# A change to a kernel

A Trainium2 kernel in raw Bass. Each change is traced through the code before it is run; then its result is given, and at the end why.

## The inputs

From the reference program:

~~~python
D_MODEL = 2048
BATCH = 1
SEQ = 512
DEPTH = 1
MEM_LEN = 256
EPS = 1e-6
HG_HEADS = 6
HG_DK = 128
HG_DV = 128
HG_WIDTH = HG_HEADS * HG_DK
HG_CHUNK = 64
DIL_GROUPS = ((128, 1), (512, 4), (2048, 16))
DIL_HEADS_PER_GROUP = 4
DIL_HEADS = DIL_HEADS_PER_GROUP * len(DIL_GROUPS)
DIL_HEAD_DIM = 64
DIL_WIDTH = DIL_HEADS * DIL_HEAD_DIM
DIL_QBLOCK = 128
ALIBI_MAX = 8.0
MEM_HEADS = 4
MEM_HEAD_DIM = 128
MEM_WIDTH = MEM_HEADS * MEM_HEAD_DIM
N_BRANCH = 3
MIX_WIDTH = HG_WIDTH + DIL_WIDTH + MEM_WIDTH
N_IN = 5 * HG_WIDTH + 3 * DIL_WIDTH + MEM_WIDTH + N_BRANCH * D_MODEL
PEER_HEADS = 8
PEER_NKEYS = 128
PEER_N_EXPERTS = PEER_NKEYS * PEER_NKEYS
PEER_HALF = 128
PEER_QDIM = 2 * PEER_HALF
PEER_TOPK = 16
PEER_TBLOCK = 64
kernel_name = "hybrid_hgrn2_dilated_mem_peer_encoder"
_drawn_inputs = setup_inputs
def setup_inputs(seed: int = 0) -> dict:
    key = jax.random.key(seed)
    ks = jax.random.split(key, 20)
    f32 = jnp.float32
    def nrm(k, shape, scale):
        return jax.random.normal(k, shape, f32) * scale
    D = D_MODEL
    return {
        "x": nrm(ks[0], (BATCH, SEQ, D), 1.0),
        "mem": nrm(ks[1], (BATCH, MEM_LEN, D), 1.0),
        "g_mix": 1.0 + nrm(ks[2], (DEPTH, D), 0.02),
        "w_in": nrm(ks[3], (DEPTH, D, N_IN), D ** -0.5),
        "b_gate": nrm(ks[4], (DEPTH, N_BRANCH * D), 0.02),
        "lb_fwd_logits": nrm(ks[5], (DEPTH + 1, HG_WIDTH), 0.1),
        "lb_bwd_logits": nrm(ks[6], (DEPTH + 1, HG_WIDTH), 0.1),
        "g_hgrn": 1.0 + nrm(ks[7], (DEPTH, HG_DV), 0.02),
        "w_mem_kv": nrm(ks[8], (DEPTH, D, 2 * MEM_WIDTH), D ** -0.5),
        "g_mem": 1.0 + nrm(ks[9], (DEPTH, D), 0.02),
        "w_up": nrm(ks[10], (DEPTH, MIX_WIDTH, D), MIX_WIDTH ** -0.5),
        "w_out": nrm(ks[11], (DEPTH, D, D), D ** -0.5),
        "g_ffn": 1.0 + nrm(ks[12], (DEPTH, D), 0.02),
        "w_peer_q": nrm(ks[13], (DEPTH, D, PEER_HEADS * PEER_QDIM), D ** -0.5),
        "peer_sub_keys": nrm(ks[14], (DEPTH, 2, PEER_NKEYS, PEER_HALF), PEER_HALF ** -0.5),
        "peer_u": nrm(ks[15], (DEPTH, PEER_N_EXPERTS, D), D ** -0.5),
        "peer_v": nrm(ks[16], (DEPTH, PEER_N_EXPERTS, D), 0.5),
        "g_final": 1.0 + nrm(ks[17], (D,), 0.02),
    }
def setup_inputs(seed=0):
    import zlib
    import numpy as np
    out = dict(_drawn_inputs(seed))
    spreads = {}
    factors = {'b_gate': 5.08, 'g_hgrn': 14.327, 'g_mem': 7.655, 'g_final': 7.988, 'g_ffn': 3.147}
    for name, (base, spread) in spreads.items():
        noise = np.random.default_rng([zlib.crc32(name.encode()), seed]).standard_normal(out[name].shape)
        drawn = base * np.exp(spread * noise) if base else spread * noise
        out[name] = __import__('jax').numpy.asarray(drawn.astype(out[name].dtype))
    for name, factor in factors.items():
        out[name] = (out[name] * factor).astype(out[name].dtype)
    return out
~~~

## The kernel

This version passes the check below. Parts that the changes do not touch are left out, as marked.

~~~python
from contextlib import ExitStack
import concourse.bass as bass
from concourse import mybir
ALU = mybir.AluOpType
ACT = mybir.ActivationFunctionType
F32 = mybir.dt.float32
F32R = mybir.dt.float32r
U32 = mybir.dt.uint32
I32 = mybir.dt.int32
AX_X = mybir.AxisListType.X
P = 128
D = 2048
KT = D // P
T = 512
TT = T // P
# ... lines 16 to 18 left out
HG = 6
DIL_G = 3
DIL_S = 2
MH = 4
PH = 8
TOPK = 16
NK = 128
LEVELS = [64, 32, 16, 8, 4, 2, 1]
HT = 8
HW = HT * P
DMW = T + 3 * P
# ... lines 30 to 39 left out
N_GATE = 3 * KT
# ... lines 41 to 51 left out
TD = T - P
TG = TD // P
# ... lines 54 to 58 left out
PAIRS_FROM = U_1 + U_2 + 2
PAIRS = (NK - PAIRS_FROM) // 2
SEVEN = ["11", "s2", "12", "s3", "s1", "22", "s4"]
TH = T // 2
assert PAIRS % 4 == 0 and 2 * PAIRS_FROM % 4 == 0
# ... lines 64 to 66 left out
C_ID, C_ONE, C_DM = 0, P, 2 * P
# ... lines 68 to 79 left out
    def __init__(self, sem, names, base=0):
        self.sem, self.names, self.n = sem, list(names), len(names)
# ... lines 82 to 88 left out
    def at(self, name, it=0):
        return it * self.n + (self.base + self.where[name])
    def wait(self, eng, name, it=0):
# ... lines 92 to 103 left out
def mem_names():
# ... lines 105 to 113 left out
    dve += steps(("mx", "nm"), 0) + steps(("mx", "nm"), 1) + steps(("rc", "sp"), 0)
    for k, (h, tt) in enumerate(u):
        dve += steps(("rc", "sp"), k + 1) + [f"ev{h}{tt}"] + ([f"ov{h - 1}"] if h and tt == 0 else [])
# ... lines 117 to 130 left out
SCATTERS = [(tt, TOPK * h + k) for h in range(PH) for tt in range(TG) for k in range(TOPK)]
# ... lines 132 to 134 left out
def dil_names():
# ... lines 136 to 138 left out
    def weights(q):
        return [f"{s}{q}" for s in ("zs", "z", "rz", "w")] + [f"sp{q}{g}" for g in range(3)]
# ... lines 141 to 176 left out
def encoder_block_kernel(nc, x_t, mem_t, const, level_mask, params, sub_keys_t,
                         w_kv, w_in, w_up, w_out, w_pq, w_u, w_v, out_t):
    ctx = ExitStack()
    with ctx:
        def sb(name, shape, dt=F32):
            return ctx.enter_context(nc.sbuf_tensor(name, shape, dt))
        def sem(name):
            return ctx.enter_context(nc.semaphore(name))
# ... lines 185 to 188 left out
        res_dram = dram("residual_scratch", [KT, P, T])
        act_dram = dram("gelu_scratch", [NK, P, T])
        gates_dram = dram("gate_matrix_scratch", [NK, P, TD])
# ... lines 192 to 195 left out
        xhi = sb("x_hi", [P, KT, T], F32R)
        xlo = sb("x_lo", [P, KT, T], F32R)
# ... lines 198 to 215 left out
        psum = ctx.enter_context(nc.psum_tensor("banks", [P, 8, T], F32))
        bank = [psum[:, b] for b in range(8)]
        y_sparse = psum[:, 4:8].rearrange("p a b -> p (a b)")
# ... lines 219 to 246 left out
        sub_keys_in = sem("sub_keys_in")
        acc2_free = sem("acc2_free")
        score_done = sem("score_done")
        score_saved = sem("score_saved")
        gate_exp = sem("gate_exp")
        gate_soft = sem("gate_soft")
        zeros_made = sem("zeros_made")
        gates_zeroed = sem("gate_matrix_zeroed")
        gates_added = [sem(f"gates_added{t}") for t in range(TG)]
        gelu_out = [sem(f"gelu_out{b}") for b in range(2)]
        residual_in = sem("residual_in")
        gates_read = [sem(f"gate_matrix_in{b}") for b in range(2)]
        gelu_in = [sem(f"gelu_in{b}") for b in range(4)]
        hid_product = sem("hid_product")
        hid_hi = sem("hid_hi")
        hid_lo = sem("hid_lo")
        y_added = sem("y_added")
        result_out = sem("result_out")
        v_moved = [sem(f"v_moved{b}") for b in range(4)]
        sparse_index = sem("sparse_index")
        act_in = [sem(f"act_in{b}") for b in range(P // HID_BLOCK)]
# ... lines 268 to 276 left out
        pair_lo = sem("pair_lo")
        pair_done = sem("pair_product_done")
# ... lines 279 to 339 left out
        mhi = xlo[:, :, 0:MEM]
        mlo = xlo[:, :, MEM:2 * MEM]
# ... lines 342 to 394 left out
        sel = a(3, TT, P)
# ... lines 396 to 398 left out
        tab = cst[:, C_DM:C_DM + 3 * DMW]
        i16 = tab[:, 0:128].bitcast(U32).rearrange("p (a b c) -> p a b c", a=TT, b=2)
        i16f = tab[:, 128:256].rearrange("p (a b c) -> p a b c", a=TT, b=2)
        best = tab[:, 256:320].rearrange("p (a b) -> p a b", a=TT)
        pos = tab[:, 320:384].bitcast(U32).rearrange("p (a b) -> p a b", a=TT)
        phi = tab[:, 384:448].bitcast(U32).rearrange("p (a b) -> p a b", a=TT)
        plo = tab[:, 448:512].bitcast(U32).rearrange("p (a b) -> p a b", a=TT)
        phif = tab[:, 512:576].rearrange("p (a b) -> p a b", a=TT)
        plof = tab[:, 576:640].rearrange("p (a b) -> p a b", a=TT)
        bsum = tab[:, 768:800]
        brcp = tab[:, 800:832]
        skt = tab[:, 1024:1024 + 2 * NK].rearrange("p (a b) -> p a b", a=2)
# ... lines 411 to 414 left out
        for n in ("t2", "t1", "t4"):
            operand_t[n] = [nc.alloc_sbuf_tensor_at(f"{n}_{part}", [P, HT, TH], F32R,
                                                    offset=arena_at + 4 * (a.at + k * HT * TH))
                            for k, part in enumerate(("hi", "lo"))]
            summed_t[n] = [a(HT, TH) for _ in range(2)]
        z75 = carve(a.at + TG * T, 2, TH)
        sums = {n: v.rearrange("p a b -> p (a b)").rearrange("p (k e) -> p k e", e=P) for n, v in
                (("s2", early_a[:]), ("s3", early_b[:, 0:2]), ("s1", early_b[:, 4:6]))}
        sums["s4"] = sums["s2"]
# ... lines 424 to 435 stand in the diff
        per_token = [tab[:, 4 * TD + P * k:4 * TD + P * k + P] for k in range(5)]
        v_index, act_index = (per_token[k].bitcast(U32) for k in range(2))
        gate_sparse, act_sparse, hid_sparse = per_token[2:5]
        gate_index = tab[:, 4 * TD + 5 * P:4 * TD + (5 + TG) * P].bitcast(U32).rearrange("p (a b) -> p a b", a=TG)
        gate_place = sw.rearrange("p a b c -> p (a b c)")[:, 0:TG * P].rearrange("p (a b) -> p a b", a=TG)
        mxs = small[:, 0:8]
        rms = [small[:, 24 + TT * r:24 + TT * r + TT] for r in range(4)]
        one_over_d, epsilon = small[:, 74:75], small[:, 75:76]
        dsl = small[:, 8:14]
        dmx, dnm, ddd, ded, dsum = ([small[:, 80 + 32 * u + 4 * k:83 + 32 * u + 4 * k] for u in range(2)]
                                    for k in range(5))
        dzs, dw = (small[:, 16 + 4 * k:19 + 4 * k] for k in range(2))
        dmm, dz, drz = (small[:, 44 + k:45 + k] for k in range(3))
        hpar = small[:, 56:60]
        hdec = small[:, 60:68].rearrange("p (d t) -> p d t", d=2)
# ... lines 451 to 456 stand in the diff
        def operand_number(i, u, name):
            return 28 * i + (7 * u + SEVEN.index(name) + 1)
        def operand_slot(u, name):
            return (7 * u + SEVEN.index(name)) % 4
        def operand_source(name):
            return raw[raw_of[name]][:] if name in raw_of else sums[name]
        dil_tiles = mix_dram[0:HG].rearrange("(g s) p t -> s p g t", s=2)
        block = ctx.enter_context(nc.Block())
        @block.sync
        def _(sp):
            def stream(w, first):
                skip = 4 if first == 0 else 0
                for s in range(skip):
                    sp.dma_start(raw[s][:], w[s]).then_inc(w_loaded[s], 16)
                with sp.Fori(skip // 4, w.shape[0] // 4) as i:
                    for s in range(4):
                        sp.wait_ge(w_lo_made, 4 * i + (first + s - 3))
                        sp.dma_start(raw[s][:], w[4 * i + s]).then_inc(w_loaded[s], 16)
            zeros = early_b[:].rearrange("p a b -> p (a b)").rearrange("p (j t) -> p j t", j=HT)
            row_pieces = v_rows.rearrange("(jb jl i) (kt d) -> jb kt i jl d", jl=HT, i=P, d=P)
            def stream_and_move(w, first, pieces):
                for n in range(w.shape[0]):
                    s = n % 4
                    sp.wait_ge(w_lo_made, first + n - 3)
                    sp.dma_start(raw[s][:], w[n]).then_inc(w_loaded[s], 16)
                    if w is w_in and n in range(24, 40):
                        sp.wait_ge(zeros_made, 1)
                        sp.dma_start(gates_dram[HT * (n - 24):HT * (n - 23)].rearrange("j p t -> p j t"), zeros)\
                            .then_inc(gates_zeroed, 16)
                    if n < len(pieces):
                        q = pieces[n]
                        if q >= 4:
                            sp.wait_ge(v_moved[q % 4], 16 * (q // 4))
                        sp.dma_start(row_pieces[q // KT, q % KT], w_v[q]).then_inc(v_moved[q % 4], 16)
            def load_pair(i):
                def load(name, half):
                    sp.dma_start(raw[raw_of[name]][:], w_u[4 * i + (2 * PAIRS_FROM + half)])\
                        .then_inc(w_loaded[raw_of[name]], 16)
                if isinstance(i, int) and i == 0:
                    for s, name in enumerate(("11", "12", "21", "22")):
                        sp.wait_ge(w_lo_made, 2 * (C_U + PAIRS_FROM) + s - 3)
                        load(name, s)
                else:
                    sp.wait_ge(pair_sum, 4 * i + 3)
                    load("11", 0)
                    load("21", 2)
                    sp.wait_ge(pair_sum, 4 * i + 4)
                    load("12", 1)
                    sp.wait_ge(pair_lo, 7 * i + 6)
                    load("22", 3)
# ... lines 507 to 519 stand in the diff
                        sp.dma_start(raw[s][:], w[4 * i + s]).then_inc(w_loaded[s], 16)
            m = p = 0
            for w in (w_kv, w_in, w_up, w_out, w_pq):
                if any(w is x for x in (w_in, w_up, w_out)):
                    count = min(w.shape[0], 2 * NK - p)
                    stream_and_move(w, m, range(p, p + count))
                    p += count
                else:
# ... lines 528 to 532 left out
            with sp.Fori(1, PAIRS) as i:
# ... lines 534 to 536 left out
        def _(pool):
            def low_halves(first, end):
                with pool.Fori(first // 4, end // 4) as i:
                    for s in range(4):
                        pool.wait_ge(w_hi_made, 4 * i + (s + 1))
                        nc.gpsimd.tensor_tensor(wlo[s][:], raw[s][:], whi[s][:], ALU.subtract).then_inc(w_lo_made, 1)
            def odd_tiles(r, src, his, lows):
                for k in range(1, KT, 2):
                    norm[r][0].wait(pool, f"hi{k}")
                    odd_low[r].done(nc.gpsimd.tensor_tensor(lows[:, k], src[:, k], his[:, k], ALU.subtract), f"lo{k}")
# ... lines 547 to 550 left out
            odd_tiles(2, y, xhi, xlo)
            low_halves(2 * C_PQ + 4, 2 * (C_U + PAIRS_FROM))
            gate_values = gates_dram.rearrange("j i (t o) -> (j i t) o", o=1)
            def add_gate(tt, e):
# ... lines 555 to 557 left out
                if e % TOPK == 0 and e:
                    pool.wait_ge(gates_added[tt], 16 * e)
                nc.gpsimd.indirect_dma_start(gate_values, bass.IndirectOffsetOnAxis(gate_index[:, tt, e:e + 1], 0),
                                             sel[:, 2, tt, e:e + 1], None, compute_op=ALU.add)\
                    .then_inc(gates_added[tt], 16)
# ... lines 563 to 583 left out
            for q in range(2 * NK):
                m = 2 * C_V + 4 + q
                if m < HALVES:
                    pool.wait_ge(w_hi_made, m + 1)
                    nc.gpsimd.tensor_tensor(wlo[m % 4][:], raw[m % 4][:], whi[m % 4][:], ALU.subtract)\
# ... lines 589 to 592 left out
        def _(act):
            A = nc.scalar
            def round_half(q, s, first=False):
# ... lines 596 to 598 left out
                A.activation(whi[s][:], raw[s][:], ACT.Copy).then_inc(w_hi_made, 1)
            def ahead(n, i, per, part):
                m = 2 * n + 4 + part
# ... lines 602 to 633 left out
            def norm_hi(r, src, k, out):
                norm[r][1].wait(act, f"xn{k}")
                norm[r][0].done(A.activation(out, src, ACT.Copy), f"hi{k}")
# ... lines 637 to 653 left out
            for c in range(N_KV):
# ... lines 655 to 658 left out
                A.activation(kvm[:, c], acc[c % 2][:, 0:MEM], ACT.Copy).then_inc(acc_free, 1)
# ... lines 660 to 665 left out
                if c >= 4:
                    for k in range(4 * c - 16, 4 * c - 12):
                        norm_hi(1, src_x[:, k], k, xhi[:, k])
            norm[1][1].wait(act, f"lo{KT - 1}")
            with act.Fori(0, N_MQ // 2) as i:
                for u in range(2):
                    ahead(C_MQ + u, i, 2, 0)
                    chunk_ready(C_MQ + u, i, 2)
                    A.activation(qm[:, 2 * i + u], acc[u][:], ACT.Copy).then_inc(acc_free, 1)
                    ahead(C_MQ + u, i, 2, 1)
            def gate_chunk_out(n, i, per, b, waited):
                act.wait_ge(gate_out[b], waited + 16)
                A.activation(gst[:, b], acc[n % 2][:], ACT.Copy).then_inc(acc_free, 1)
# ... lines 679 to 702 left out
            for i in range(DIL_S):
# ... lines 704 to 712 left out
                for c in range(N_DIL):
# ... lines 714 to 720 left out
                    A.activation(in_order(qkv[:, c // 3, c % 3]), by_class(acc[n % 2]), ACT.Copy,
# ... lines 722 to 725 left out
                for q in range(len(TRIPLES)):
                    for g in range(1, 3):
                        dp.wait(act, f"pt{q}2", i)
                        da.done(A.activation(ptd[:, q % 2, TT - 1 + g], dil_turned(g), ACT.Copy), f"ev{q}{g}")
# ... lines 730 to 749 left out
            def hg_head(p, v, last=False):
# ... lines 751 to 753 left out
                for c in range(N_HGC - 1):
# ... lines 755 to 758 left out
                    if c == 0:
                        hd.wait_iterations(act, i)
                        A.activation(hq, a_[:], ACT.Copy).then_inc(acc_free, 1)
                    elif c == 1:
                        A.activation(hv, a_[:], ACT.Copy).then_inc(acc_free, 1)
# ... lines 764 to 770 left out
                for x in range(2 * N_HG_GATES + 2):
                    n = first + N_HGC - 1 + x // 2
                    final = last and x == 2 * N_HG_GATES + 1
# ... lines 774 to 776 left out
                    if x == 1:
                        chunk_ready(n, p, per)
                        A.activation(hgt, acc[n % 2][:], ACT.Copy)
# ... lines 780 to 803 left out
                    if x == 12:
                        hp.wait(act, "o", i)
                        hd.wait(act, "sb0", i)
                        if last:
# ... lines 808 to 821 left out
                if not last:
# ... lines 823 to 826 left out
            def mix_high(k):
# ... lines 828 to 831 left out
                A.activation(xhi[:, k], mix_tile(k), ACT.Copy).then_inc(mix_hi, 1)
# ... lines 833 to 844 left out
            def merge_tile(u, i, last):
                if not last:
# ... lines 847 to 853 left out
                if not last:
# ... lines 855 to 862 left out
            for k in range(KT):
# ... lines 864 to 866 left out
                A.activation(xhi[:, k], merged[:, k], ACT.Copy).then_inc(merged_hi, 1)
                if k == 1:
                    ahead(C_UP + 1, E2, 2, 1)
            def out_tile(u, i, last):
                if not last:
# ... lines 872 to 877 left out
                act.dma_start(res_dram[2 * i + u], y[:, 2 * i + u]).then_inc(residual_out, 16)
# ... lines 879 to 887 left out
            for k in range(KT):
                norm_hi(2, y[:, k], k, xhi[:, k])
            norm[2][1].wait(act, f"lo{KT - 2}")
            odd_low[2].wait(act, f"lo{KT - 1}")
            def save_scores(u, i):
                act.wait_ge(score_done, 2 * i + (u + 1))
                A.activation(scores[:, :, 2 * i + u], bank[2 + u][:].rearrange("p (a b) -> p a b", a=TT), ACT.Copy)\
                    .then_inc(score_saved, 1)
            def query_chunk(u, i):
                chunk_ready(C_PQ + u, i, 2)
                A.activation(qpt[:, u], acc[u][:], ACT.Copy).then_inc(acc2_free, 1)
# ... lines 899 to 933 left out
            A.activation(sel[:, 2], sel[:, 2], ACT.Exp).then_inc(gate_exp, 1)
            expert_chunks(U_1, U_2)
            def operand_hi(i, u, name):
# ... lines 937 to 941 left out
                if isinstance(n, int) and n <= 4:
                    act.wait_ge(half_done, 2 * (C_U + PAIRS_FROM) + n - 4)
                else:
                    act.wait_ge(pair_done, n - 4)
                A.activation(whi[operand_slot(u, name)][:], operand_source(name), ACT.Copy).then_inc(pair_hi, 1)
# ... lines 947 to 956 left out
            def quarter_sums_hi():
                for k, n in enumerate(("t1", "t2", "t4")):
                    act.wait_ge(t_step, T_READY[k])
                    A.activation(operand_t[n][0][:], summed_t[n][1], ACT.Copy).then_inc(t_hi, 1)
            def third_sum_hi():
                act.wait_ge(half_done, 2 * (C_U + PAIRS_FROM) - 1)
                for k in range(2):
                    A.activation(xhi[:, 4 * k:4 * k + 4, TH:T], t3_parts[k], ACT.Copy).then_inc(t_hi, 1)
            quarter_sums_hi()
            last_chunk_ahead(PAIRS_FROM - 2, ("11", "s2"))
            last_chunk_ahead(PAIRS_FROM - 1, ("12", "s3"), third_sum_hi)
            def load_gates(s, r):
                act.dma_start(gsb[:, r], gates_dram[bass.ds(8 * s + 4 * r, 4)].rearrange("j p t -> p j t"))\
                    .then_inc(gates_read[r], 16)
            def load_gelu(s, k):
# ... lines 972 to 978 stand in the diff
                    load_gelu((k + 4) // 8, (k + 4) % 8)
            def value_hi(s):
# ... lines 981 to 989 stand in the diff
                def result(j):
                    act.wait_ge(pair_out, 16 * i + (4 * (u + 1) + j))
# ... lines 992 to 1017 stand in the diff
                        act.wait_ge(hid_product, k + 1)
                        load_gelu(0, k + 4)
# ... lines 1020 to 1039 stand in the diff
                gelu(eg.rearrange("p a b -> p (a b)")[:, TH:3 * TH], eg.rearrange("p a b -> p (a b)")[:, TH:3 * TH])
# ... lines 1041 to 1053 stand in the diff
            for r in range(2):
                load_gates(1, r)
            for b in range(2):
                act.wait_ge(gelu_out[b], 16 * (NK // 2) + 16)
            def sub_block(s, par, prepare, more):
                for x in range(KT):
                    if prepare and x in PREPARED_AT:
                        k = PREPARED_AT.index(x)
                        hidden(s + 1, k, 1 - par)
                        if k < 4:
                            load_gelu(s + 1, k + 4)
                        elif more:
                            load_gelu(s + 2, k - 4)
                        if more and k % 4 == 3:
                            load_gates(s + 2, k // 4)
                    m = 2 * C_V + KT * par + x + 4
                    if isinstance(s, int) and s == 15:
                        if x == 0:
                            act.wait_ge(rows_added, P)
                            for c in range(4):
                                A.activation(saved[:, T * c:T * c + T], bank[4 + c], ACT.Copy).then_inc(sparse_saved, 1)
# ... lines 1075 to 1077 left out
                        square_tile(3, yv, x, T)
                    elif isinstance(s, int):
# ... lines 1080 to 1090 left out
            for k in range(0, KT, 2):
                norm[3][1].wait(act, f"xn{k + 1}")
                act.dma_start(out_t[k:k + 2].rearrange("k p t -> p k t"), yv[:, k:k + 2]).then_inc(result_out, 16)
            act.wait_ge(result_out, 16 * (KT // 2))
        @block.vector
        def _(dve):
# ... lines 1097 to 1103 left out
            dve.sem_inc(pair_lo, 7)
# ... lines 1105 to 1132 left out
            for d in range(2):
                for l in range(2):
                    link(V.tensor_tensor(sh[:, d, l], lgt[:, d, l], mx[:, d], ALU.subtract))
            def norm_rest(r, src, width, gcol, his=None, lows=None):
# ... lines 1137 to 1142 left out
                def lo(k):
                    na_.wait(dve, f"hi{k}")
                    nd_.done(V.tensor_tensor(lows[:, k], src[:, k], his[:, k], ALU.subtract), f"lo{k}")
# ... lines 1146 to 1169 left out
            norm_rest(1, src_x, T, P_MIX, xhi, xlo)
# ... lines 1171 to 1189 left out
            def mem_weights(k):
                if k < len(units):
# ... lines 1192 to 1195 left out
                    md.done(V.tensor_scalar(pm[:, u], pm[:, u], mxs[:, 6 + u:7 + u], None, ALU.mult), f"sp{n}")
# ... lines 1197 to 1227 left out
            table_step(V.tensor_scalar(apart, place, small[:, 78:79], None, ALU.subtract))
# ... lines 1229 to 1237 left out
            for s in range(4):
                same = slice(32 * s, 32 * s + 32)
                table_step(V.tensor_copy(wide[same, same], apart[same, same]))
            for i in range(DIL_S):
# ... lines 1242 to 1249 left out
                def maxima(q):
# ... lines 1251 to 1265 left out
                    dd.done(V.tensor_scalar(ddd[u], dmx[u], dmm, None, ALU.subtract), f"dd{q}")
                def weights(q):
# ... lines 1268 to 1277 left out
                    for g in range(3):
                        lo, hi = (P * v for v in key_tiles(g, TRIPLES[q][0]))
                        dd.done(V.tensor_scalar(pd[:, u, g, lo:hi], pd[:, u, g, lo:hi], dw[:, g:g + 1], None,
                                                ALU.mult), f"sp{q}{g}")
# ... lines 1282 to 1310 left out
            def hg_head(pair, v, last=False):
                i = 2 * pair + v
                hd.done(V.tensor_copy(hpar, lbt[:, i]), "par")
                for d in range(2):
                    dve.wait_ge(acc_free, pair * (2 * N_H) + (C_H + N_H * v + 2 + d + 3))
# ... lines 1316 to 1331 left out
                def level_diff(l):
                    L = LEVELS[l]
                    for d in range(2):
# ... lines 1335 to 1339 left out
                        hd.done(V.tensor_tensor(o, b, ref.unsqueeze(3).broadcast_to([P, TT, P // (2 * L), 2 * L]),
                                                ALU.subtract), f"t{l}{d}")
# ... lines 1342 to 1349 left out
                for l in range(7):
# ... lines 1351 to 1356 left out
                    def half(ap, odd):
                        return ap.rearrange("p (m c) -> p m c", c=2 * L)[:, :, L * odd:L * odd + L]
                    b = l % 2
                    hd.done(V.tensor_tensor(half(hql[:, b], 1), half(hq, 1), half(he[:, 0], 1), ALU.mult), f"qo{l}")
                    hd.done(V.tensor_tensor(half(hql[:, b], 0), half(hq, 0), half(he[:, 1], 0), ALU.mult), f"qe{l}")
                    hd.done(V.tensor_tensor(half(hkl[:, b], 0), half(hk[:, 0], 0), half(he[:, 0], 0), ALU.mult), f"ke{l}")
                    hd.done(V.tensor_tensor(half(hkl[:, b], 1), half(hk[:, 1], 1), half(he[:, 1], 1), ALU.mult), f"ko{l}")
                    if l:
                        keep_level(l - 1)
                for d in range(2):
                    ha.wait(dve, "eo6", i)
                    hd.done(V.tensor_tensor(ht[:, d].rearrange("p (a b) -> p a b", a=TT),
                                            hb[:, d, :, 1 - d:P + 1 - d],
                                            hb[:, d, :, P:P + 1].broadcast_to([P, TT, P]), ALU.subtract), f"ts{d}")
# ... lines 1371 to 1396 left out
                if last:
# ... lines 1398 to 1400 left out
                if last:
# ... lines 1402 to 1412 left out
            def mix_low(k):
                dve.wait_ge(mix_hi, k + 1)
                V.tensor_tensor(xlo[:, k], mix_tile(k), xhi[:, k], ALU.subtract).then_inc(mix_lo, 1)
            with dve.Fori(0, HG // 2 - 1) as pair:
                for v in range(2):
                    hg_head(pair, v)
# ... lines 1419 to 1424 left out
            def merged_low(k):
                dve.wait_ge(merged_hi, k + 1)
                V.tensor_tensor(xlo[:, k], merged[:, k], xhi[:, k], ALU.subtract).then_inc(merged_lo, 1)
            def merge_tile(u, i, last=False):
                j = 2 * i + u
                between = merged_low if last else (lambda k: None)
# ... lines 1431 to 1436 left out
                if last:
                    V.memset(nrm, 0.0).then_inc(summed[2], 1)
                dve.wait_ge(half_done, 4 * i + (2 * C_UP + 2 * u + 2))
                between(0)
                between(1)
                up.done(V.tensor_tensor(umul[:, 0], gt[:, u, 0], bk[0][:], ALU.mult), "m2")
                between(2)
                up.done(V.tensor_tensor(umul[:, 1], gt[:, u, 2], bk[2][:], ALU.mult), "m3")
                between(3)
                up.wait(dve, "m2", j)
                up.done(V.tensor_tensor(merged[:, 2 * i + u], merged[:, 2 * i + u], umul[:, 0], ALU.add), "a1")
                between(4)
# ... lines 1449 to 1457 left out
            def residual_tile(u, i, last=False):
# ... lines 1459 to 1462 left out
                if not last:
# ... lines 1464 to 1473 left out
            norm_rest(2, y, T, P_FFN, xhi, xlo)
            with dve.Fori(0, PH) as i:
# ... lines 1476 to 1513 left out
                tk.done(V.tensor_tensor(sel[:, 2, :, bass.ds(TOPK * i, TOPK)], best,
                                        best[:, :, 0:1].broadcast_to([P, TT, TOPK]), ALU.subtract), "sub")
# ... lines 1516 to 1521 left out
                for p, f in ((0, phif), (1, plof)):
# ... lines 1523 to 1530 left out
                    tk.done(V.reduce_sum(sel[:, p, :, bass.ds(TOPK * i, TOPK)], eq2, AX_X), f"out{p}")
            dve.wait_ge(gate_exp, 1)
            e = sel[:, 2].rearrange("p a (h k) -> p (a h) k", k=TOPK)
# ... lines 1534 to 1543 left out
            for t in range(TG):
                index_step(3 + t, V.tensor_scalar(small[:, 68 + t:69 + t], small[:, 79:80], float(P * t), None, ALU.add))
            index_step(6, V.scalar_tensor_tensor(gate_place, sel[:, 1, 0:TG], float(P), sel[:, 0, 0:TG],
                                                 ALU.mult, ALU.add))
            for t in range(TG):
                index_step(7 + t, V.tensor_scalar(gate_place[:, t], gate_place[:, t], float(TD), small[:, 68 + t:69 + t],
                                                  ALU.mult, ALU.add))
            index_step(10, V.tensor_copy(gate_index, gate_place))
            index_step(11, V.tensor_scalar(small[:, 78:79], small[:, 79:80], float(TD), None, ALU.add))
            index_step(12, V.scalar_tensor_tensor(hid_sparse, sel[:, 1, TT - 1], float(P), sel[:, 0, TT - 1],
# ... lines 1554 to 1557 left out
            index_step(16, V.tensor_copy(gate_sparse, sel[:, 2, TT - 1]))
# ... lines 1559 to 1563 left out
            def quarter(v, a_, b):
                return v[:, HT * a_:HT * a_ + HT, TH * b:TH * b + TH]
            (h11, h12, h21, h22), (l11, l12, l21, l22) = ([quarter(v, a_, b) for a_ in range(2) for b in range(2)]
                                                          for v in (xhi, xlo))
            other = summed_t["t4"][0]
            quarter_step(V.tensor_tensor(other, l22, l12, ALU.subtract))
            for k, part in enumerate(t3_parts):
                four = slice(4 * k, 4 * k + 4)
                quarter_step(V.tensor_tensor(part, h22[:, four], h12[:, four], ALU.subtract))
                quarter_step(V.tensor_tensor(part, part, other[:, four], ALU.add))
            t1, t2, t4 = (summed_t[n][1] for n in ("t1", "t2", "t4"))
            quarter_step(V.tensor_tensor(other, l12, l11, ALU.subtract))
            quarter_step(V.tensor_tensor(t1, h12, h11, ALU.subtract))
            quarter_step(V.tensor_tensor(t1, t1, other, ALU.add))
            assert step[0] == T_READY[0]
            quarter_step(V.tensor_tensor(t2, h22, t1, ALU.subtract))
            quarter_step(V.tensor_tensor(t2, t2, l22, ALU.add))
            assert step[0] == T_READY[1]
            quarter_step(V.tensor_tensor(t4, h21, t2, ALU.subtract))
            quarter_step(V.tensor_tensor(t4, t4, l21, ALU.add))
            assert step[0] == T_READY[2]
            for k, n in enumerate(("t1", "t2", "t4")):
                dve.wait_ge(t_hi, k + 1)
                V.tensor_tensor(operand_t[n][1][:], summed_t[n][1], operand_t[n][0][:], ALU.subtract).then_inc(t_lo, 1)
            def third_sum_low():
                for k in range(2):
                    dve.wait_ge(t_hi, 4 + k)
                    V.tensor_tensor(xlo[:, 4 * k:4 * k + 4, TH:T], t3_parts[k], xhi[:, 4 * k:4 * k + 4, TH:T],
                                    ALU.subtract).then_inc(t_lo, 1)
# ... lines 1593 to 1595 left out
            def weight_sum(i, u, k):
# ... lines 1597 to 1600 left out
                if k == 2:
                    weights_in(i, u, "11")
                    dve.wait_ge(pair_sum, 16 * i + (4 * (u + 1) + 1))
                    ins = V.tensor_tensor(sums["s2"], sums["s1"], a11, ALU.subtract)
                if k == 3:
                    ins = V.tensor_tensor(sums["s3"], a11, a21, ALU.subtract)
                if k == 4:
                    weights_in(i, u, "12")
                    ins = V.tensor_tensor(sums["s4"], a12, sums["s2"], ALU.subtract)
                ins.then_inc(pair_sum, 1)
            def operand_lo(i, u, name):
                dve.wait_ge(pair_hi, operand_number(i, u, name))
                s = operand_slot(u, name)
                V.tensor_tensor(wlo[s][:], operand_source(name), whi[s][:], ALU.subtract).then_inc(pair_lo, 1)
            weight_sum(0, 0, 1)
            weight_sum(0, 0, 2)
            operand_lo(0, 0, "11")
            weight_sum(0, 0, 3)
            operand_lo(0, 0, "s2")
# ... lines 1620 to 1626 stand in the diff
                    dve.wait_ge(pair_out, 16 * i + (4 * (u + 1) + j))
                def stored(b):
                    dve.wait_ge(gelu_out[b], 64 * i + 16 * (PAIRS_FROM // 2 + u) + 16)
                def add(out, x, banks):
                    V.tensor_tensor(out, x, banks, ALU.add).then_inc(pair_out, 1)
                def both(b):
                    return bank[b][:].rearrange("p (z t) -> p z t", z=2)
                following = (i + 1, 0) if u == 3 else (i, u + 1)
                operand_lo(i, u, "s1")
                weight_sum(i, u, 4)
                operand_lo(i, u, "22")
                done(3)
                dve.wait_ge(pair_copied, 4 * i + (u + 2))
                dve.wait_ge(pair_gelu, 12 * i + (3 * u + 1))
                add(z6_c11, first_product.unsqueeze(1).broadcast_to([P, 2, TH]), both(5))
# ... lines 1642 to 1648 stand in the diff
                    weight_sum(*following, 2)
                done(5)
                result(1)
                add(z75, z6_c11[:, 0:1].broadcast_to([P, 2, TH]), both(6))
# ... lines 1653 to 1666 stand in the diff
                if not last:
                    operand_lo(*following, "s3")
            def product(s, k):
                dve.wait_ge(gates_read[k // 4], 16 * s + 16)
# ... lines 1671 to 1695 stand in the diff
                    block = slice(e, e + HID_BLOCK)
                    dve.wait_ge(act_in[e // HID_BLOCK], 16 * HID_BLOCK)
                    V.tensor_tensor(hid_sparse[:, block], act_sparse[:, block], gate_sparse[:, block], ALU.mult)\
                        .then_inc(sparse_index, 1)
                    dve.wait_ge(sparse_index, N_INDEX + 1 + e // HID_BLOCK)
                if e == 0:
                    V.tensor_scalar(y_sparse, rows[:, 0], hid_sparse[:, 0:1], None, ALU.mult).then_inc(rows_added, 1)
                else:
                    dve.wait_ge(rows_added, e)
                    V.scalar_tensor_tensor(y_sparse, rows[:, e % ROW_BUFS], hid_sparse[:, e:e + 1], y_sparse,
                                           ALU.mult, ALU.add).then_inc(rows_added, 1)
# ... lines 1707 to 1714 stand in the diff
                    if s:
                        dve.wait_ge(y_added, q + 1 - KT)
                    if s == 15 and x == 0:
                        dve.wait_ge(sparse_turned, 1)
                        for k in range(KT):
                            ins = V.tensor_tensor(yv[:, k, TD:T], yv[:, k, TD:T],
                                                  y_sparse[:, P * k:P * k + P], ALU.add)
                        ins.then_inc(sparse_saved, 1)
                        dve.wait_ge(sparse_saved, 5)
                    V.tensor_tensor(yv[:, x, 0:TD], yv[:, x, 0:TD], bank[x % 4][:, 0:TD], ALU.add).then_inc(y_added, 1)
                    if s < 15 and x - 1 in PREPARED_AT:
                        low_part(s + 1, PREPARED_AT.index(x - 1), (s + 1) % 2)
# ... lines 1727 to 1730 left out
            norm_rest(3, yv, T, P_FIN)
        @block.tensor
        def _(pe):
# ... lines 1734 to 1736 left out
            def half(m, s, out, tiles, k0, first, last, his=xhi, los=xlo, ready=None, width=T):
                pe.wait_ge(w_lo_made, m + 1)
                for k in tiles:
# ... lines 1740 to 1742 left out
                    f, e = first and k == tiles[0], last and k == tiles[-1]
# ... lines 1744 to 1747 left out
            def chunk_half(n, i, per, x, width=T, halves=1, **operands):
                s = (2 * n + x) % 4
                ins = half(i * (2 * per) + (2 * n + x), s, acc[n % 2][:, 0:width], list(range(8)), 8 * x, x == 0,
# ... lines 1751 to 1760 left out
            def mean_of_squares(r, width, sums):
                last = square_slot(r, KT - 1, width)
                pe.wait_ge(summed[r], sums)
                pe.wait_ge(squared[r], KT)
                for tt in range(width // P):
                    for s, part in enumerate((nrm, last)):
                        ins = M.matmul(norm_bank(r)[:, tt:tt + 1], part[:, P * tt:P * tt + P], one_over_d,
# ... lines 1768 to 1825 left out
            for k, (h, tt) in enumerate(units):
# ... lines 1827 to 1832 left out
                md.wait(pe, f"sp{h}{tt}")
# ... lines 1834 to 1843 left out
            for i in range(DIL_S):
                first = C_D + i * N_D
                def scores_of(q):
                    tt, a_ = TRIPLES[q]
                    r = slice(64 * a_, 64 * a_ + 64)
# ... lines 1849 to 1875 left out
                for q, (tt, a_) in enumerate(TRIPLES):
# ... lines 1877 to 1881 left out
                    for g in range(3):
                        dd.wait(pe, f"sp{q}{g}", i)
# ... lines 1884 to 1909 left out
            def hg_head(p, v):
# ... lines 1911 to 1922 left out
                for x in range(2 * N_HG_GATES + 2):
# ... lines 1924 to 1955 left out
                    if x == 12:
                        hd.wait(pe, "sb0", i)
                        for tt in range(TT):
                            o = bank[6][:, P * tt:P * tt + P]
                            cols = slice(P * tt, P * tt + P)
# ... lines 1961 to 1973 left out
            def merge_half(u, i, x, halves=1, ready=None):
                bk = [b[:] for b in bank[3 * u:3 * u + 3]]
                m = 4 * i + (2 * C_UP + 2 * u + x)
                if x == 0:
                    up.wait(pe, "m3", 2 * i + (u - 2))
                    half(m, 2 * u, bk[1], range(HG), 0, True, True, ready=ready)
                    ins = half(m, 2 * u, bk[2], range(HG, HT), 0, True, False, ready=ready)
                else:
                    half(m, 2 * u + 1, bk[2], range(2), HT, False, True, ready=ready)
                    ins = half(m, 2 * u + 1, bk[0], range(2, HT), HT, True, True, ready=ready)
# ... lines 1984 to 2000 left out
            def scores_of(u, i):
                pe.wait_ge(acc2_free, 2 * i + (u + 3))
                if u or not isinstance(i, int):
# ... lines 2004 to 2034 left out
            def product_of(i, u, name, out, k0, b0, his=xhi, los=xlo):
                pe.wait_ge(pair_lo, operand_number(i, u + 1, name))
                s = operand_slot(u, name)
                cols = slice(b0, b0 + TH)
# ... lines 2039 to 2043 left out
                ins.then_inc(pair_done, 1)
            def pair(i, u):
                def result(j):
                    pe.wait_ge(pair_out, 16 * i + (4 * u + j))
                pe.wait_ge(pair_copied, 4 * i + (u + 1))
                product_of(i, u, "11", bank[4][:, 0:TH], 0, 0)
                pe.wait_ge(t_lo, 2)
                result(1)
                product_of(i, u, "s2", bank[5][:, 0:TH], 0, 0, *operand_t["t2"])
                product_of(i, u, "12", bank[5][:, TH:T], HT, 0)
                pe.wait_ge(t_lo, 5)
                result(3)
                product_of(i, u, "s3", bank[6][:, 0:TH], 0, TH)
                product_of(i, u, "s1", bank[6][:, TH:T], 0, 0, *operand_t["t1"])
                result(4)
                product_of(i, u, "22", bank[7][:, 0:TH], 0, 0, *operand_t["t4"])
                product_of(i, u, "s4", bank[7][:, TH:T], HT, TH)
            with pe_loop(0, PAIRS // 4 - 1) as i:
                for u in range(4):
                    pair(i, u)
            for u in range(4):
                pair(PAIRS // 4 - 1, u)
            pe.sem_inc(half_done, 4 * PAIRS)
            pe.wait_ge(acc2_free, 2 * PH + PAIRS_FROM + 2)
            def sub_block_products(s, par):
                first = isinstance(s, int) and s == 0
                for x in range(KT):
# ... lines 2071 to 2074 left out
                    if isinstance(s, int) and s == 15 and x == 2:
# ... lines 2076 to 2080 left out
                    half(m, (2 * C_V + x) % 4, bank[x % 4][:, 0:TD], list(range(8)), 8 * par, True, True, width=TD,
# ... lines 2082 to 2114 left out
def kernel(**inputs):
# ... lines 2116 to 2131 left out
    gates = w_in[:, 5 * HG * P + 18 * P + MH * P:].reshape(D, N_GATE, P)
    g = N_MEM_GATES
    order = [mq, gates[:, :g].reshape(D, -1)]
    for s in range(DIL_S):
        order += [dil[:, :, :, s].reshape(D, -1), gates[:, g:g + N_DIL_GATES].reshape(D, -1)]
        g += N_DIL_GATES
    for h in range(HG):
        order += [hg[:, :, h].reshape(D, -1), gates[:, g:g + N_HG_GATES].reshape(D, -1)]
# ... lines 2140 to 2165 left out
~~~

## The check

Each version is built for the chip and then run in the instruction-level simulator with its race detector on. The run must end, and the outputs must be finite and agree with the reference within bounds. A version can fail by a data race, a semaphore race, a deadlock, NaN or inf, wrong values, a read of memory that it has not written, or a refusal by the build. The simulator fills memory that was never written with NaN and refuses most reads of bytes that still belong to an earlier tile. The race detector takes semaphore waits and drains, with what follows from them, as order. Queue order serves between TensorE's matmuls and transposes, except in the row-tile case below; on another engine it does not order a compute instruction's write after an earlier compute instruction's read, whatever the distance. It also counts as data races, when nothing orders them, two engines on one PSUM bank and 32-partition quadrant, reads included; two matmuls from different row tiles of one tiling mode into one bank and quadrant; and two Pool instructions in which different Q7 cores both read or both write the same 16 partitions, the cores being counted from each operand's start partition. A wait on an engine's compute instruction covers its earlier compute instructions. Most reads of SBUF or PSUM bytes last written under another tensor's name are refused, padding included.

## Change 1, to the kernel above

~~~diff
--- before.py
+++ after.py
@@ -424,12 +424,13 @@
         t3_parts = [tab[:, 0:4 * TH].rearrange("p (k t) -> p k t", k=4),
                     early_b[:, 2:4].rearrange("p a b -> p (a b)").rearrange("p (k t) -> p k t", k=4)]
         z6_c11 = cst[:, C_SCAN:C_SCAN + 2 * TH].rearrange("p (z t) -> p z t", z=2)
-        first_product = tab[:, 3 * TD:3 * TD + TH]
+        first_product = sel[:, 0, 0:2].rearrange("p a b -> p (a b)")
         quads = eg.rearrange("p a b -> p (a b)").rearrange("p (h c t) -> p c h t", h=2, c=2)
         a = Area(2 * T)
         yv = a(KT, T)
         rows = a(ROW_BUFS, D)
         htmp = lmask[:].rearrange("p a b -> p (a b)").bitcast(F32)[:, 0:2 * TD].rearrange("p (u t) -> p u t", u=2)
+        htmp_first = psum[:, 2:4, 0:TD]
         gsb = early_b[:].rearrange("p a b -> p (a b)").rearrange("p (r j t) -> p r j t", r=2, j=4)
         agb = tab[:, 0:4 * TD].rearrange("p (a b) -> p a b", a=4)
         saved = rows[:, 0]
@@ -451,6 +452,8 @@
         bgc = small[:, 68:74].rearrange("p (u b) -> p u b", u=2)
         lbs = small[:, 80:160]
         gate_cols = gate_dram.rearrange("(b j) p t -> j p b t", b=3)
+        def products(s):
+            return htmp_first if isinstance(s, int) and s == 0 else htmp
         raw_of = {"11": 0, "12": 1, "21": 2, "22": 3}
         pair_load = (2 * (C_U + PAIRS_FROM)) // 4
         last_pair = PAIRS - 1
@@ -507,13 +510,28 @@
             def stream_values(w, first):
                 def load(s):
                     sp.dma_start(raw[s][:], w[s]).then_inc(w_loaded[s], 16)
+                def gates(r):
+                    sp.dma_start(gsb[:, r], gates_dram[4 * r:4 * r + 4].rearrange("j p t -> p j t"))\
+                        .then_inc(gates_read[r], 16)
+                def residual(part):
+                    four = slice(TT * part, TT * part + TT)
+                    sp.dma_start(yv[:, four], res_dram[four].rearrange("k p t -> p k t")).then_inc(residual_in, 16)
                 sp.wait_ge(pair_sum, 4 * PAIRS + 3)
                 load(0)
                 load(2)
+                for t in range(TG):
+                    sp.wait_ge(gates_added[t], 16 * P)
+                sp.wait_ge(pair_lo, 7 * PAIRS + 4)
+                gates(0)
+                sp.wait_ge(pair_lo, 7 * PAIRS + 5)
+                gates(1)
                 sp.wait_ge(pair_sum, 4 * PAIRS + 4)
                 load(1)
                 sp.wait_ge(pair_lo, 7 * PAIRS + 6)
                 load(3)
+                sp.wait_ge(pair_done, 7 * PAIRS - 2)
+                for part in range(TT):
+                    residual(part)
                 with sp.Fori(1, w.shape[0] // 4) as i:
                     for s in range(4):
                         sp.wait_ge(w_lo_made, 4 * i + (first + s - 3))
@@ -972,7 +990,7 @@
                 act.dma_start(agb[:, k % 4], act_dram[8 * s + k, :, 0:TD]).then_inc(gelu_in[k % 4], 16)
             def hidden(s, k, half):
                 act.wait_ge(hid_product, 8 * s + (k + 1))
-                A.activation(xhi[:, 8 * half + k, 0:TD], htmp[:, k % 2], ACT.Copy).then_inc(hid_hi, 1)
+                A.activation(xhi[:, 8 * half + k, 0:TD], products(s)[:, k % 2], ACT.Copy).then_inc(hid_hi, 1)
             def hidden_first(k):
                 hidden(0, k, 0)
                 if k >= 2:
@@ -981,9 +999,6 @@
                 act.wait_ge(w_loaded[s], 16 * (2 * C_V // 4) + 16)
                 act.wait_ge(pair_done, 7 * PAIRS - 3 + s)
                 A.activation(whi[s][:], raw[s][:], ACT.Copy).then_inc(w_hi_made, 1)
-            def load_residual(part):
-                act.dma_start(yv[:, HT * part:HT * part + HT], res_dram[HT * part:HT * part + HT].rearrange("k p t -> p k t"))\
-                    .then_inc(residual_in, 16)
             def pair(i, u, last=False):
                 def done(j):
                     act.wait_ge(pair_done, 28 * i + (7 * u + j))
@@ -992,26 +1007,16 @@
                 def gelu(out, src):
                     A.activation(out, src, ACT.Gelu).then_inc(pair_gelu, 1)
                 following = (i + 1, 0) if u == 3 else (i, u + 1)
-                if last:
-                    for t in range(TG):
-                        act.wait_ge(gates_added[t], 16 * P)
-                    act.wait_ge(pair_lo, 7 * PAIRS + 4)
-                    load_gates(0, 0)
                 done(1)
                 act.wait_ge(pair_out, 16 * i + (4 * u + 1))
                 A.activation(first_product, bank[4][:, 0:TH], ACT.Copy).then_inc(pair_copied, 1)
                 operand_hi(i, u, "s1")
                 operand_hi(i, u, "22")
-                if last:
-                    load_residual(0)
-                    act.wait_ge(pair_lo, 7 * PAIRS + 5)
-                    load_gates(0, 1)
                 operand_hi(i, u, "s4")
                 result(1)
                 act.wait_ge(gelu_out[0], 64 * i + 16 * (PAIRS_FROM // 2 + u) + 16)
                 gelu(quads[:, 0, 0], z6_c11[:, 1])
                 if last:
-                    load_gelu(0, 3)
                     act.sem_inc(w_hi_made, 4 * PAIRS)
                     value_hi(0)
                     for k in range(2):
@@ -1020,20 +1025,16 @@
                     hidden_first(0)
                     hidden_first(1)
                     value_hi(1)
-                    load_residual(1)
-                    hidden_first(2)
+                    for k in range(2, 8):
+                        hidden_first(k)
+                    value_hi(2)
+                    value_hi(3)
                 else:
                     operand_hi(*following, "11")
                     operand_hi(*following, "s2")
                 result(3)
                 gelu(quads[:, 1, 1], quads[:, 1, 1])
-                if last:
-                    hidden_first(3)
-                    value_hi(2)
-                    hidden_first(4)
-                    hidden_first(5)
-                    value_hi(3)
-                else:
+                if not last:
                     operand_hi(*following, "12")
                     operand_hi(*following, "s3")
                 result(4)
@@ -1041,13 +1042,10 @@
                 act.wait_ge(pair_gelu, 12 * i + (3 * (u + 1) + 3))
                 for b in range(2):
                     act.dma_start(act_dram[8 * i + (PAIRS_FROM + 2 * u + b)].rearrange("p (h t) -> p h t", h=2), quads[:, b])                        .then_inc(gelu_out[b], 16)
-                if last:
-                    hidden_first(6)
-                    hidden_first(7)
             with act.Fori(0, PAIRS // 4 - 1) as i:
                 for u in range(4):
                     pair(i, u)
-            for k in range(3):
+            for k in range(4):
                 load_gelu(0, k)
             for u in range(4):
                 pair(PAIRS // 4 - 1, u, u == 3)
@@ -1620,7 +1618,7 @@
             third_sum_low()
             operand_lo(0, 0, "12")
             operand_lo(0, 0, "s3")
-            def pair(i, u, last=False, between=lambda k: None):
+            def pair(i, u, last=False, between=lambda: None):
                 def done(j):
                     dve.wait_ge(pair_done, 28 * i + (7 * u + j))
                 def result(j):
@@ -1642,7 +1640,7 @@
                 operand_lo(i, u, "s4")
                 if last:
                     dve.sem_inc(w_lo_made, 4 * PAIRS)
-                    between(0)
+                    between()
                 else:
                     operand_lo(*following, "11")
                     weight_sum(*following, 1)
@@ -1653,14 +1651,10 @@
                 stored(1)
                 result(2)
                 add(quads[:, 1, 1], z75[:, 0], bank[6][:, TH:T])
-                if last:
-                    between(1)
-                else:
+                if not last:
                     weight_sum(*following, 3)
                     operand_lo(*following, "s2")
                     operand_lo(*following, "12")
-                if last:
-                    between(2)
                 done(7)
                 stored(0)
                 add(eg.rearrange("p a b -> p (a b)")[:, TH:3 * TH].rearrange("p (z t) -> p z t", z=2), z75, both(7))
@@ -1671,25 +1665,24 @@
                 dve.wait_ge(gelu_in[k % 4], 32 * s + 16 * (k // 4 + 1))
                 if not (isinstance(s, int) and s == 0 and k < 2):
                     dve.wait_ge(hid_lo, 8 * s + (k - 1))
-                V.tensor_tensor(htmp[:, k % 2], agb[:, k % 4], gsb[:, k // 4, k % 4], ALU.mult).then_inc(hid_product, 1)
+                V.tensor_tensor(products(s)[:, k % 2], agb[:, k % 4], gsb[:, k // 4, k % 4], ALU.mult)\
+                    .then_inc(hid_product, 1)
             def low_part(s, k, half):
                 dve.wait_ge(hid_hi, 8 * s + (k + 1))
-                V.tensor_tensor(xlo[:, 8 * half + k, 0:TD], htmp[:, k % 2], xhi[:, 8 * half + k, 0:TD], ALU.subtract)\
+                V.tensor_tensor(xlo[:, 8 * half + k, 0:TD], products(s)[:, k % 2], xhi[:, 8 * half + k, 0:TD], ALU.subtract)\
                     .then_inc(hid_lo, 1)
-            def first_hidden(part):
-                if part == 0:
-                    product(0, 0)
-                    product(0, 1)
-                for k in ((), (0, 1), (2, 3, 4, 5))[part]:
+            def first_hidden():
+                product(0, 0)
+                product(0, 1)
+                for k in range(8):
                     low_part(0, k, 0)
-                    product(0, k + 2)
+                    if k < 6:
+                        product(0, k + 2)
             with dve.Fori(0, PAIRS // 4 - 1) as i:
                 for u in range(4):
                     pair(i, u)
             for u in range(4):
                 pair(PAIRS // 4 - 1, u, u == 3, first_hidden)
-            for k in range(6, 8):
-                low_part(0, k, 0)
             def add_row(e):
                 dve.wait_ge(rows_in[e % ROW_BUFS], 16 * (e // ROW_BUFS) + 16)
                 if e % HID_BLOCK == 0:
@@ -1707,8 +1700,8 @@
             for s in range(16):
                 for x in range(KT):
                     q = KT * s + x
-                    if s == 0 and x % HT == 0:
-                        dve.wait_ge(residual_in, 16 * (x // HT) + 16)
+                    if s == 0 and x % TT == 0:
+                        dve.wait_ge(residual_in, 16 * (x // TT) + 16)
                     if s < 15 and x in PREPARED_AT:
                         product(s + 1, PREPARED_AT.index(x))
                     dve.wait_ge(half_done, 2 * C_V + q + 1)
~~~

### Trace

1. The hunks, in order.
- `first_product` moves from `tab[:, 3*TD:3*TD+TH]` to `sel[:, 0, 0:2]` (256 words); new `htmp_first = psum[:, 2:4, 0:TD]`, banks 2 and 3.
- `products(s)` picks `htmp_first` for the integer s == 0.
- SP `stream_values` takes over the two gate loads into `gsb` (`gates_read`) and the residual loads into `yv`, now four DMAs of 4 tiles on the single semaphore `residual_in`.
- ACT `hidden` reads `products(s)`; `load_residual` goes.
- ACT last `pair`: the gate loads, residual loads and `load_gelu(0, 3)` go; `hidden_first(3..7)`, `value_hi(2)`, `value_hi(3)` move ahead of `result(3)`; `load_gelu(0, 0..3)` runs before the last four pairs.
- DVE last `pair`: one `between()` does all eight products and low parts of s = 0; `product` and `low_part` use `products(s)`.
- DVE main loop waits `residual_in >= 16*(x//TT)+16` at x = 0, 4, 8, 12.

2. Sizes. T = 512, TT = 4, TD = 384, TH = 256, HT = 8, KT = 16. The old `first_product` was tab words 1152..1408, inside `agb[:, 3]` (1152..1536). After the move `agb[:, 3]` is free, so `load_gelu(0, 3)` may run earlier. `t3_parts[0]` is tab 0..1024 and `per_token` starts at 1536, so slot 3 overlaps neither.

3. New home of `first_product`. `sel` is [P, 3, TT, P]; `sel[:, 0, 0:2]` is 2 × 128 = 256 = TH words. Its last reader is DVE `index_step(6, ...)`, reading `sel[:, 0, 0:TG]`. The first ACT write comes after `done(1)`, that is `pair_done >= 1`; PE's first product waits `pair_lo >= 8`, raised by DVE `operand_lo(0, 0, "11")`, later in DVE program order than step 6. A wait on an engine's compute instruction covers its earlier compute instructions, so the write follows the read. The Pool scatters read `sel[:, 2]` only. ACT writes the bytes before DVE reads them (`pair_copied`), under the same tensor.

4. Gate loads on SP. The last pair is pair PAIRS−1; ACT's number for operand j (1-based in SEVEN) is 7(PAIRS−1)+j, and `pair_lo` carries the initial `sem_inc(pair_lo, 7)`, so the low half of operand j leaves `pair_lo` = 7·PAIRS + j. `gsb[:, 0]` is the first half of `early_b`, holding `sums["s3"]` (`early_b[:, 0:2]`, j = 4) and `t3_parts[1]`; the wait `7*PAIRS+4` covers s3. `gsb[:, 1]` holds `sums["s1"]` (`early_b[:, 4:6]`, j = 5); the wait is `+5`. `weight_sum(i, u, 4)` reads `sums["s2"]` in `early_a`. These are the values ACT used before, with the `gates_added[t] >= 16*P` waits carried over. `gates_read[r]` has one DMA in flight each until `load_gates(1, r)`, which ACT issues after `hidden_first(7)`, itself behind `hid_product >= 8`.

5. Cycle through SP? Order: `pair_sum +3`, loads 0 and 2, gates, `pair_sum +4`, load 1, `pair_lo +6`, load 3, `pair_done −2`. DVE in the last pair runs lo s1 (+5), `weight_sum 4`, lo 22 (+6), lo s4, then `between()`. SP's `pair_sum` and `pair_lo` waits up to load 3 are met before `between()`, which needs `gates_read`. No loop there.

6. Cycle between ACT and DVE in the last pair. ACT: `value_hi(0)` waits `pair_done >= 7*PAIRS−3` (product 4, s3). PE's s3 waits `result(3)` of the previous pair, and 22 waits `result(4)` of the previous pair: on PE `16i+4u+j`, on ACT and DVE `16i+4(u+1)+j`, so PE is one pair behind and already released. `value_hi(3)` waits `pair_done >= 7*PAIRS`, needing lo s4, done before `between()`. Products: DVE `product(0,0)`, `(0,1)`; ACT `hidden_first(0)`, `(1)`; DVE `low_part 0`, `product(0,2)` (`hid_lo >= 1`); and so on. `product(0,4)` needs `gelu_in[0] >= 32`, from `load_gelu(0,4)` issued after `hid_product >= 1`. `product(0,6)` needs `load_gelu(0,6)` from `hidden_first(2)`, issued after `hid_product >= 3`. The chain advances each time; no deadlock.

7. `xhi`/`xlo` writes. `hidden(0,k,0)` writes `xhi[:, k, 0:TD]`, k = 0..7. PE reads tiles 0..7 in "11" (cols 0:256) and "s3" (cols 256:512, product 4); "12" and "s4" read tiles 8..15. `value_hi(0)` waits for product 4 before the first write. DVE's `xlo` writes follow `hid_hi`. Ordered.

8. Banks 2 and 3. DVE writes fp32 from two SBUF inputs; ACT reads; DVE `low_part` reads one PSUM input and one SBUF input: legal. Per bank: product k (DVE) → hidden k (ACT, `hid_product`) → low k (DVE, `hid_hi`) → product k+2 (`hid_lo >= k+1`). ACT on bank 2 and DVE on bank 3 may overlap, different banks. Earlier users: score banks, read by ACT long before; the pair products use banks 4..7. PE's later write to bank 2 at x = 2 follows the `ready` on the hidden halves, whose lines are left out.

9. Can the residual overwrite live data? `yv = a(KT, T)` starts at arena offset 2T. SP waits `pair_done >= 7*PAIRS−2`: product 5 (s1, operand t1) is done, but product 6 ("22", `operand_t["t4"]`) may still run, and `z75` is still to be written and read by DVE. The old code loaded tiles 0..7 after `pair_done >= 7*PAIRS−5` and tiles 8..15 after `value_hi(1)`, that is `7*PAIRS−2`. So both old conditions are implied. The operands are laid out t2, t1, t4, 4096 words each, matching tiles 0..7 over t2/t1 and t4 beyond; the starting offset is left out. The extra wait chain ACT had is not needed for t1 or t2.

10. The shared semaphore. SP issues four DMAs back to back with no wait between them, each `.then_inc(residual_in, 16)`. DVE waits 16 at x = 0, 32 at x = 4, 48 at x = 8, 64 at x = 12, then reads and writes `yv[:, x, 0:TD]`. Does 16 mean part 0 has landed? The Trainium skill, DMA: Bandwidth & Descriptors, states that completion is not FIFO per issuing engine, and that with two DMAs in flight on one semaphore the later one's early engine completions can fill the count before the first has landed. Here 16 can be made of increments from any of the four parts.

11. Why the old version was safe with two DMAs is not needed, but a difference is visible: the final wait, 64, is unambiguous, and the first two now face up to four DMAs together. Correction to that: the old first wait of 16 also faced two DMAs. `load_residual(1)` was issued after `load_residual(0)` with no wait on `residual_in`; ACT's waits between them were on others, `hid_product`, `pair_done`, `w_loaded` among them. The old DVE wait of 16 came after both issues and that version passed. Both old DMAs came from one queue with the same shape, as the new four do from SP. The skill page adds that each engine's increment is a strongly ordered write landing after that engine's earlier writes; with 128 partitions, k = 16 for all four, though a fast engine can still post several parts ahead. The hazard is therefore the same in kind as one the check already accepted, and nothing new distinguishes it except count and queue.

12. Removed ACT waits. `gates_added` and `pair_lo +4/+5` now reach ACT through `hid_product`. `z75` and `quads` keep their `result` and `stored` waits. `yv` loads now issue from SP; `res_dram` was written by ACT DMAs (`residual_out`), and whether SP is transitively behind that wait rests on lines left out; any engine waiting on it before the pairs passes it on through `pair_done`.

13. Weighing. No cycle, no illegal operand and no unordered buffer access was found. The riskiest new access is DVE's update of `yv` after a partial count on `residual_in`; second is the DMA into `yv`, closed by `sp.wait_ge(pair_done, 7 * PAIRS - 2)`. The partial count could be flagged as a semaphore race, yet its two-DMA form passed. The forecast is a pass, with a semaphore race as the main alternative.

Verdict before the run: it passes the check (chance of passing: 62 in 100).

### Result

The version failed with a semaphore race.

~~~text
SemaphoreRace: DVE (I-10362) waits for semaphore $150 residual_in >= 16, which can be met by SP (I-1340) (incremented it to 16) and also by SP (I-1343) (incremented it to 64): on hardware the wait may pass after either.
~~~

## Trying a fix

Step 10 already found this: I-1340 and I-1343 are `residual` DMAs on SP, so the count of 16 for part 0 can come from a later part. Each of the four parts needs its own semaphore, which keeps the four-tile loads and the staged DVE waits.

~~~diff
--- before.py
+++ after.py
@@ -255,5 +255,5 @@
         gates_added = [sem(f"gates_added{t}") for t in range(TG)]
         gelu_out = [sem(f"gelu_out{b}") for b in range(2)]
-        residual_in = sem("residual_in")
+        residual_in = [sem(f"residual_in{b}") for b in range(TT)]
         gates_read = [sem(f"gate_matrix_in{b}") for b in range(2)]
         gelu_in = [sem(f"gelu_in{b}") for b in range(4)]
@@ -516,5 +516,5 @@
                 def residual(part):
                     four = slice(TT * part, TT * part + TT)
-                    sp.dma_start(yv[:, four], res_dram[four].rearrange("k p t -> p k t")).then_inc(residual_in, 16)
+                    sp.dma_start(yv[:, four], res_dram[four].rearrange("k p t -> p k t")).then_inc(residual_in[part], 16)
                 sp.wait_ge(pair_sum, 4 * PAIRS + 3)
                 load(0)
@@ -1702,5 +1702,5 @@
                     q = KT * s + x
                     if s == 0 and x % TT == 0:
-                        dve.wait_ge(residual_in, 16 * (x // TT) + 16)
+                        dve.wait_ge(residual_in[x // TT], 16)
                     if s < 15 and x in PREPARED_AT:
                         product(s + 1, PREPARED_AT.index(x))
~~~

Each semaphore receives one DMA's 16, and DVE waits for that 16 before the four tiles it covers, so no other increment can meet a wait. Three more semaphores are needed; the residual was number 150 of 256, so they likely fit. The remaining risk is a second fault: `first_product` in `sel` now lives until the last pair, and the left-out `rows` gathers may reuse those words. A left-out use of `residual_in` would also break. Chance of passing: 80 in 100.

The patched version passed the check.

The run confirms that no printed or left-out use of `residual_in` clashes with the list, and that the three extra semaphores fit; the patched version was not run on a chip. The forecast's worries over `rows` and left-out uses were guesses at left-out lines, and the check reported neither. The patch cures the fault and gives up no part of the change: four loads on SP, four staged waits.

## Why change 1 failed

The Trainium skill, DMA: Bandwidth & Descriptors, gives the rule: for DMAs like these, with k = 16, each of the 16 engines posts its own +1, after its earlier writes. On a chip, DVE could add onto stale `yv`. Before the change, ACT issued `load_gelu(0, 6)` after `load_residual(1)`, and DVE waited `gelu_in[2] >= 32` in `product(0, 6)` first, so both loads had landed; this is likely why the check accepted it.

The trace in hindsight. Step 10 found the fault: "16 can be made of increments from any of the four parts." Step 11 dismissed it: "nothing new distinguishes it except count and queue." It assumed that the old two-DMA form was equally exposed, having examined only ACT's waits between the two issues, not what DVE had waited for before its own wait.

After the move, the SP DMAs behind the residual loads are the `Fori` weight loads, and no printed DVE wait before x = 0 depends on them. The queue change was likely the deciding difference. Step 13 ranked this access riskiest, but its "No cycle, no illegal operand and no unordered buffer access was found" is false for DVE's update of `yv`, and it carried the error into its forecast of a pass.

The wait counts of steps 4, 6 and 9 hold, and those lines stand unchanged in the patched version. Two layouts there are misread, without effect on the result. In step 4, `gsb` has rows of 384 words, so `gsb[:, 0]` is `early_b[:, 0:3]` and holds only half of `t3_parts[1]`. In step 9, tiles 0..7 are 4096 words, the size of one operand, and the old load of them after `7*PAIRS−5` (product 2) implies that they avoid t1.

To carry over. When several DMAs that share one semaphore are moved to another queue or split further, look at each wait below the total count. It is safe when every increment that it does not count is ordered after the wait or after the increments that it counts, or when the waiter is already ordered behind the completion of all the DMAs; otherwise it can be ambiguous. Find what covered the partial wait in the old code and check that it moved with the DMAs.
